# A change to a kernel

A Trainium2 kernel in raw Bass. Each change is traced through the code before it is run; then its result is given, and at the end why.

## The inputs

From the reference program:

~~~python
D_MODEL = 2048
BATCH = 1
SEQ = 512
DEPTH = 1
DEC_BATCH = 1
DEC_SEQ = 64
PAST_LEN = 512
CHUNK = 64
LEFT_CHUNKS = 8
ATT_WINDOW = LEFT_CHUNKS * CHUNK
BAND = ATT_WINDOW + CHUNK
D_ATT = D_MODEL // 2
D_SSM = D_MODEL - D_ATT
HEAD_DIM = 64
N_ATT_HEADS = D_ATT // HEAD_DIM
REL_CLIP = 2 * CHUNK
SSM_GROUP = 16
N_SSM_GROUPS = D_SSM // SSM_GROUP
SSM_STATE = 64
PEER_HEADS = 8
PEER_TOPK = 16
N_KEYS = 128
N_EXPERTS = N_KEYS * N_KEYS
PEER_DKEY = 256
PEER_DHALF = PEER_DKEY // 2
PEER_BLOCK = 128
DN_ALPHA = (2.0 * DEPTH) ** 0.25
DN_BETA = (8.0 * DEPTH) ** -0.25
LN_EPS = 1e-5
RMS_EPS = 1e-6
kernel_name = 'hybrid_stream_encoder_chunkattn_s5_peer_step'
~~~

The reference program's inputs, by name, type and shape:

~~~text
x_prompt: float32 [1, 512, 2048]
x_sample: float32 [1, 64, 2048]
cache_attn_k: float32 [1, 1, 512, 16, 64]
cache_attn_v: float32 [1, 1, 512, 16, 64]
state_ssm_re: float32 [1, 1, 64, 64]
state_ssm_im: float32 [1, 1, 64, 64]
w_in: float32 [1, 2048, 4096]
rel_bias: float32 [1, 16, 257]
norm_attn_g: float32 [1, 1024]
ssm_a_re: float32 [1, 64, 64]
ssm_a_im: float32 [1, 64, 64]
ssm_log_dt: float32 [1, 64]
ssm_b_re: float32 [1, 64, 64, 16]
ssm_b_im: float32 [1, 64, 64, 16]
ssm_c_re: float32 [1, 64, 16, 64]
ssm_c_im: float32 [1, 64, 16, 64]
ssm_d: float32 [1, 64, 16]
ssm_glu_w: float32 [1, 64, 16, 16]
ssm_glu_b: float32 [1, 64, 16]
norm_ssm_g: float32 [1, 1024]
w_out: float32 [1, 2048, 2048]
ln1_g: float32 [1, 2048]
ln1_b: float32 [1, 2048]
peer_wq: float32 [1, 2048, 2048]
peer_keys: float32 [1, 8, 2, 128, 128]
peer_u: float32 [1, 16384, 2048]
peer_v: float32 [1, 16384, 2048]
ln2_g: float32 [1, 2048]
ln2_b: float32 [1, 2048]
~~~

## The kernel

This version passes the check below. Parts that the changes do not touch are left out, as marked.

~~~python
import math
from contextlib import ExitStack
import numpy as np
import concourse.bass as bass
from concourse import mybir
F32 = mybir.dt.float32
U32 = mybir.dt.uint32
ALU = mybir.AluOpType
ACT = mybir.ActivationFunctionType
AX = mybir.AxisListType
P = 128
D = 2048
KT = D // P
TP, TS = 512, 64
T = TP + TS
CH = 64
H, DH = 16, 64
NPAIR = H // 2
REL = 128
EXT = 6 * P
BW = TP + P
GRP, SG, SN = 64, 16, 64
SL = 8
GP = GRP // 2
NW = SL + 1
PH, TOPK, NKEY = 8, 16, 128
KK = PH * TOPK
NA = TS + P
NB = T - NA
CA, CB = NA // SL, NB // SL
CSMP = TS // SL
# ... lines 32 to 35 left out
NGA = 2
# ... lines 37 to 39 left out
EB = 128
EC = 16
EAHEAD = 32
NE = 2 * KK
ALPHA = 2.0 ** 0.25
LN_EPS, RMS_EPS = 1e-5, 1e-6
NEG = -1e30
LOWEST = -3.0e38
HIGHEST = 3.0e38
MAGIC = 12582912.0
C1 = 6.28125
C2 = float(np.float32(2 * math.pi - C1))
C3 = float(np.float32(2 * math.pi - C1 - C2))
PI_IN = 3.1415925
W_U, W_Q, W_K, W_V, W_MIX, W_WQ = 0, 8, 16, 24, 32, 48
N_UA, N_VA, N_KA, N_QA = 0, 8, 16, 24
N_UB = [48, 49, 66, 67, 68, 69, 70, 71]
N_MA, N_WA = 32, 50
# ... lines 58 to 67 stand in the diff
        if first <= n < first + count:
            return w + n - first
    return W_U + N_UB.index(n)
ROWS = ([("u", 0, s) for s in range(STEPS[0])] + [("u", 1, s) for s in range(STEPS[1])]
        + [("v", 0, s) for s in range(STEPS[0])] + [("v", 1, s) for s in range(STEPS[1])]
        + [("u", 2, s) for s in range(KK)] + [("v", 2, s) for s in range(KK)]
        + [("v", 3, s) for s in range(KK)] + [("v", 4, s) for s in range(KK)])
R_V0 = STEPS[0] + STEPS[1]
R_V1 = R_V0 + STEPS[0]
R_U2 = R_V1 + STEPS[1]
R_V2 = R_U2 + KK
R_V3 = R_V2 + KK
R_V4 = R_V3 + KK
NR = len(ROWS)
SLOT_FROM = [0, 0, TOPK, TOPK, STEPS[0] + 6, R_U2 + 16]
def ring():
    held = [None] * len(SLOT_FROM)
    turns = [0] * len(SLOT_FROM)
    out = []
    for i in range(NR):
        free = [j for j in range(len(SLOT_FROM)) if i >= SLOT_FROM[j]]
        j = min(free, key=lambda j: (-1 if held[j] is None else held[j], j))
# ... lines 90 to 93 left out
PLACE = ring()
PARTS = [(0, 0, KK), (1, 0, KK // 2), (2, 0, KK // 2), (2, KK // 2, KK // 2)]
FIRST, LAST = [p[:2] for p in PARTS], [(t, lo + n) for t, lo, n in PARTS]
# ... lines 97 to 102 left out
class Chain:
    def __init__(self, eng, sem):
        self.eng, self.sem, self.n = eng, sem, 0
    def __call__(self, ins):
        ins.then_inc(self.sem, 1)
        self.n += 1
        self.eng.wait_ge(self.sem, self.n)
    def zero(self):
        if self.n:
            self.eng.sem_clear(self.sem)
        self.n = 0
def build(nc, a, o):
    ctx = ExitStack()
    with ctx:
        sem = lambda name: ctx.enter_context(nc.semaphore(name))
# ... lines 118 to 120 left out
        L = [low[:, 512 * j:512 * j + 512] for j in range(4)]
        def at(off, n, parts=P):
            return arena[0:parts, off:off + n]
        CONST, GWO, FO, WO, KO, VO, VSO, XO = 0, 768, 1792, 6656, 10752, 15360, 18432, 19456
# ... lines 125 to 137 left out
        kT = at(KO, 8 * T).rearrange("p (m t) -> p m t", m=8)
        vA = at(VO, 8 * NA).rearrange("p (m t) -> p m t", m=8)
# ... lines 140 to 142 left out
        uPA = at(H7, 8 * NA).rearrange("p (m s c) -> p m s c", m=8, s=SL)
        uPB = at(H1, 8 * NB).rearrange("p (m s c) -> p m s c", m=8, s=SL)
        U8A = at(43712, GRP * CA).rearrange("p (g c) -> p g c", g=GRP)
        U8B = at(H2, GRP * CB).rearrange("p (g c) -> p g c", g=GRP)
# ... lines 147 to 155 left out
        Gb = [at(FO + 256 * j, 256).rearrange("p (r k h) -> p r k h", r=2, k=SL) for j in range(2)]
        CAz = [at(FO + 512 + 288 * j, 288).rearrange("p (r n) -> p r n", r=2) for j in range(4)]
        tD = [at(FO + 3744 + 256 * j, 256).rearrange("p (r k h) -> p r k h", r=2, k=SL) for j in range(2)]
        tP = [at(FO + 4256 + 288 * j, 288).rearrange("p (r k h) -> p r k h", r=2, k=NW) for j in range(2)]
        GT = [at(FO + 2208 + 256 * j, 256) for j in range(4)]
        KE = [at(FO + 3232 + 256 * j, 256, SG) for j in range(2)]
# ... lines 162 to 167 left out
        relb = at(KO, 257, H)
        ext = at(KO + 320, EXT, H)
# ... lines 170 to 203 left out
        lane = lambda ab, k: ab[k // 8][:, k % 8, :]
        catA, catB = (qA, tokA), (qB, tokB)
        half = lambda ab, c: ab[c // 2][:, 4 * (c % 2):4 * (c % 2) + 4, :]
# ... lines 207 to 234 left out
        uscrA = nc.dram_tensor("u_scratch_a", [1024, SL, CA], F32).ap()
        uscrB = nc.dram_tensor("u_scratch_b", [1024, SL, CB], F32).ap()
        yscrA = nc.dram_tensor("y_scratch_a", [1024, SL, CA], F32).ap()
        yscrB = nc.dram_tensor("y_scratch_b", [1024, SL, CB], F32).ap()
        kext = nc.dram_tensor("kernel_scratch", [GRP, SG, 15 * SG], F32).ap()
        tscr = nc.dram_tensor("toeplitz_scratch", [GP, P, 2, P], F32).ap()
        cscr = nc.dram_tensor("c_scratch", [GP, P, 2, P], F32).ap()
        gscr = nc.dram_tensor("g_scratch", [GP, P, 2 * P], F32).ap()
        escr = nc.dram_tensor("distance_scratch", [H, EXT], F32).ap()
        mscr = nc.dram_tensor("bias_scratch", [H, P, BW], F32).ap()
        x1scr = nc.dram_tensor("x1_scratch", [NT, P, D], F32).ap()
        vscr = nc.dram_tensor("v_scratch", [2, P, D], F32).ap()
        ascr = nc.dram_tensor("expert_scratch", [EB * P * NSD, 1], F32).ap()
        ssm_in, consts_in, xa_in, xb_in = sem("ssm_in"), sem("consts_in"), sem("xa_in"), sem("xb_in")
        w_in = [sem(f"w_in{j}") for j in range(2)]
        slab_done, slab_out = sem("slab_done"), sem("slab_out")
        relb_in, ext_done, ext_stored, zero_done, zeros_stored, bias_done, mscr_made = (
            sem(n) for n in ("relb_in", "ext_done", "ext_stored", "zero_done", "zeros_stored", "bias_done",
                             "mscr_made"))
        dtx, sq_r, trig, tables = sem("dt_ready"), sem("angles_reduced"), sem("trig_done"), sem("ssm_tables")
        u_stored, u_moved = [[sem(f"{n}_{g}") for g in "ab"] for n in ("u_stored", "u_moved")]
        g_built, ca_built, gtr, gt_ready = (sem(n) for n in ("g_built", "ca_built", "g_transposed", "gt_ready"))
        ca_stored = [sem(f"ca_stored{j}") for j in range(4)]
        gt_stored = [sem(f"gt_stored{j}") for j in range(4)]
        ke_stored = [sem(f"ke_stored{j}") for j in range(2)]
        k_done, k_out, s_done, s_out = (sem(n) for n in ("k_done", "k_out", "s_done", "s_out"))
        g_in = [sem(f"g_in{j}") for j in range(8)]
        t_made = [sem(f"t_made{j}") for j in range(2)]
        h_ready = sem("h_ready")
        y_in = [sem(f"y_in{j}") for j in range(8)]
        y_done, y_out, y_stored, y_moved = (
            [sem(f"{n}_{g}") for g in "ab"] for n in ("y_done", "y_out", "y_stored", "y_moved"))
        kv_out, outs = sem("kv_out"), sem("outputs_stored")
        a_in = [sem(f"a_in{j}") for j in range(2)]
        vt_done, vt_out = sem("vt_done"), sem("vt_out")
        sc_done, mn_ready, ex_done, p_ready, pt_done, pt_out, o_done, o_out = (
            sem(n) for n in ("sc_done", "mn_ready", "ex_done", "p_ready", "pt_done", "pt_out", "o_done", "o_out"))
        gw_ready, yd_ready, gelu_done, gate_done, sig_done, gated = (
            sem(n) for n in ("gw_ready", "yd_ready", "gelu_done", "gate_done", "sig_done", "ssm_gated"))
        sq_ready, sq_used, rt_done, rs_used, cat_ready = (
            sem(n) for n in ("sq_ready", "sq_used", "rt_done", "rs_used", "cat_ready"))
        ln_in, xt_in, xin_free, mt_done, res_ready, var_ready, sd_ready, x1_ready = (
            sem(n) for n in ("ln_in", "xt_in", "xin_free", "mt_done", "res_ready", "var_ready", "sd_ready",
                             "x1_ready"))
        x1t_done, x1t_out, x1_stored = sem("x1t_done"), sem("x1t_out"), sem("x1_stored")
        keys_in, score_done, score_out = sem("keys_in"), sem("score_done"), sem("score_out")
        gx, ge, idx_ready = sem("gate_logits"), sem("gate_exp"), sem("idx_ready")
        placed = sem("x1_placed")
        got = [sem(f"row_got{j}") for j in range(len(SLOT_FROM))]
        used = sem("row_used")
        e_got = [sem(f"e_got{j}") for j in range(4)]
        dots_ready, act_ready, wts_ready = sem("dots_ready"), sem("act_ready"), sem("wts_ready")
        staged, v_stored = sem("v_staged"), sem("v_stored")
        x1p_in = sem("x1_p1_in")
        ud_in = [sem(f"ud_in{j}") for j in range(4)]
        ud_used, a_out = sem("ud_used"), sem("a_out")
        a_st = [sem(f"a_stored{j}") for j in range(4)]
        ln2_in, early_in, late_in = sem("ln2_in"), sem("early_sums_in"), sem("late_x1_in")
        var2, sd2, y_ready = sem("var2"), sem("sd2"), sem("y_ready")
# ... lines 294 to 299 stand in the diff
                for n in range(first, first + count):
                    if n >= 2:
                        sp.wait_ge(slab_done, n - 1)
                    sp.dma_start(wring[n % 2].rearrange("p k c -> p (k c)"), a["w"][slab_weight(n)]
                                 ).then_inc(w_in[n % 2], 16)
            def ca_store(g):
                sp.wait_ge(ca_built, g + 1)
                sp.dma_start(cscr[g], CAz[g % 4][:, :, SG:NW * SG]).then_inc(ca_stored[g % 4], 16)
            def gt_store(g):
                sp.wait_ge(gt_ready, g + 1)
                sp.dma_start(gscr[g], GT[g % 4]).then_inc(gt_stored[g % 4], 16)
            def y_tables(group, g):
                if g >= 8:
                    sp.wait_ge(y_done[group], g - 7)
                sp.wait_ge(t_made[g // 16], 16 * 16)
                sp.dma_start(Tt[g % 8].rearrange("p g n -> p (g n)"), tscr[g].rearrange("p g n -> p (g n)")
                             ).then_inc(y_in[g % 8], 16)
                sp.dma_start(CAy[g % 8], cscr[g]).then_inc(y_in[g % 8], 16)
            def pair_in(group, m):
                b = m % 2
                if m >= 2:
                    sp.wait_ge(o_done, (0, NUA)[group] + PER[group] * (m - 1))
                if group == 0:
                    sp.dma_start(cK[b], a["ck"][m]).then_inc(a_in[b], 16)
                    sp.dma_start(cV[b].rearrange("p k n -> p (k n)"), a["cv"][m]).then_inc(a_in[b], 16)
                    for hh in range(2):
                        sp.dma_start(MbS[b][64 * hh:64 * hh + 64], mscr[2 * m + hh, 0:TS, 0:T]).then_inc(a_in[b], 16)
                    sp.dma_start(MbA[b], mscr[2 * m:2 * m + 2].rearrange("h p c -> p h c")[:, :, TP:BW]
                                 ).then_inc(a_in[b], 16)
                else:
                    sp.dma_start(MbB[b], mscr[2 * m:2 * m + 2].rearrange("h p c -> p h c")).then_inc(a_in[b], 16)
            def tokens(t, xin):
                t0, n = TILES[t]
                for r0 in range(0, P, n):
# ... lines 334 to 349 stand in the diff
            gt_store(GP - 1)
            weights(N_VA + NDEALT + 2, 3)
            for q in range(4):
                sp.wait_ge(ca_stored[q], 16 * GP // 4)
            sp.wait_ge(tables, 1)
            for g in range(8):
                y_tables(0, g)
            weights(N_QA + 1, 1)
            sp.wait_ge(mscr_made, 16)
            for i in range(6):
                for g in range(8 + 4 * i, 12 + 4 * i):
                    y_tables(0, g)
                weights(N_QA + 2 + i, 1)
                if i < 2:
                    pair_in(0, i)
            sp.wait_ge(y_out[0], 2)
            for t in range(SL):
                sp.dma_start(yscrA.rearrange("(g h) s c -> s h g c", h=SG)[t],
                             U8A[t * SG:(t + 1) * SG]).then_inc(y_stored[0], 16)
            sp.wait_ge(slab_out, N_VA + 8)
            sp.dma_start(o["v_t"].rearrange("(m p) t -> p m t", p=P)[:, :, 0:NA], vA).then_inc(kv_out, 16)
            for m in range(2, NPAIR):
                pair_in(0, m)
            weights(N_MA, 2)
# ... lines 374 to 380 left out
            weights(N_MA + 2, 16)
            sp.wait_ge(xin_free, 1)
            tokens(1, xinA)
            weights(N_WA, 16)
            weights(N_UB[2], 6)
            weights(N_VB, 2)
# ... lines 387 to 395 left out
            weights(N_VB + 2, 4)
            for b in range(3):
                for g in range(8 * b + 8, 8 * b + 16):
                    g_table(g)
                weights(N_VB + 6 + b, 1)
# ... lines 401 to 403 left out
            weights(N_KB + 1, 7)
            for b in range(3):
                for g in range(8 * b + 8, 8 * b + 16):
                    y_tables(1, g)
                weights(N_QB + b, 1)
            weights(N_QB + 3, 3)
            sp.wait_ge(h_ready, 2)
            sp.dma_start(o["h"], last.rearrange("p s r g -> p (s r g)")).then_inc(outs, 16)
            sp.wait_ge(y_stored[1], 16 * SL * 4)
            sp.dma_start(yB, yscrB.rearrange("(m p) s c -> p m (s c)", p=P)).then_inc(y_moved[1], 16)
            weights(N_QB + 6, 2)
            sp.wait_ge(slab_out, N_QB)
            sp.dma_start(o["k_t"].rearrange("(m p) t -> p m t", p=P), kT).then_inc(kv_out, 16)
# ... lines 417 to 420 left out
            weights(N_MB, 2)
# ... lines 422 to 428 left out
            weights(N_MB + 2, 16)
            weights(N_WB + 2, 14)
# ... lines 431 to 449 left out
            for j in range(EB):
# ... lines 451 to 453 left out
                if j == EB - 12:
# ... lines 455 to 458 left out
            for j in range(EB - 4, EB):
                products_out(j)
            sp.wait_ge(ud_used, EB)
            for t in (3, 4):
                sp.dma_start(x1f[t], x1scr[t]).then_inc(late_in, 16)
            for t in range(NT):
                t0, n = TILES[t]
                sp.wait_ge(y_ready, t + 1)
                sp.dma_start(o["y"][t0:t0 + n, :], x1f[t][0:n]).then_inc(outs, 16)
            sp.wait_ge(outs, 16 * (NT + 1))
        @block.gpsimd
        def _(pool):
            link = Chain(pool, pool_chain)
            pool.wait_ge(ext_done, 1)
            pool.dma_start(escr, ext).then_inc(ext_stored, 16)
            pool.wait_ge(zero_done, 1)
            pool.dma_start(kext.rearrange("(g a) h n -> (a h) g n", a=8)[:, :, 0:7 * SG],
                           zer.rearrange("p (g n) -> p g n", g=8)).then_inc(zeros_stored, 16)
# ... lines 477 to 492 stand in the diff
                cvv = lambda t: t[:, g, :].unsqueeze(1).unsqueeze(1).to_broadcast([P, 2, NW, SG])
                if g >= 4:
                    pool.wait_ge(k_done, g - 3)
                    pool.wait_ge(ca_stored[g % 4], 16 * (g // 4))
                nc.gpsimd.tensor_tensor(tP[0], wv(WrNWi), cvv(Cr), ALU.mult)
                link(nc.gpsimd.tensor_tensor(tP[1], wv(NWiNWr), cvv(Ci), ALU.mult))
# ... lines 499 to 509 stand in the diff
            def gather(i):
                kind, t, s = ROWS[i]
                j, turn, before = PLACE[i]
                if i < KK:
                    if s % TOPK == 0:
                        pool.wait_ge(idx_ready, s // TOPK + 1)
                elif s == 0 and kind == "u" or i == R_V3 or i == R_V4:
                    pool.wait_ge(idx_ready, PH + t)
                if before is not None:
                    pool.wait_ge(used, before + 1)
                elif j < 4:
                    pool.wait_ge(placed, 1)
                    pool.wait_ge(x1_stored, 32)
                    if j >= 2:
                        pool.wait_ge(idx_ready, PH)
                elif j == 4:
# ... lines 526 to 529 left out
                pool.indirect_dma_start(
                    out=slot[j], out_offset=None, in_=a["peer_" + kind],
                    in_offset=bass.IndirectOffsetOnAxis(ap=idx[:, t * KK + s:t * KK + s + 1], axis=0)
                    ).then_inc(got[j], 16)
            def e_products(e):
# ... lines 535 to 537 left out
                pool.indirect_dma_start(
                    out=dots[:, 3 * KK + e:3 * KK + e + 1], out_offset=None, in_=ascr,
                    in_offset=bass.IndirectOffsetOnAxis(ap=idxe[:, e:e + 1], axis=0)).then_inc(e_got[q % 4], 16)
# ... lines 541 to 550 left out
            for b in range(4):
                pool.wait_ge(a_st[b], 16 * EB // 4)
# ... lines 553 to 560 left out
        def _(act):
# ... lines 562 to 566 left out
            act.dma_start(relb, a["rel_bias"]).then_inc(relb_in, 16)
            for name, dst in (("ident", ident), ("block", blk), ("iota", iota), ("ssm_d", dvec), ("glu_b", glub),
                              ("g_attn", gA), ("g_ssm", gS)):
                act.dma_start(dst, a[name]).then_inc(consts_in, 16)
            act.dma_start(glw, a["glu_w"].rearrange("p (m k) -> p m k", m=8)).then_inc(consts_in, 16)
            act.wait_ge(ssm_in, 16 * 9)
            nc.scalar.activation(dt, ldt, ACT.Exp).then_inc(dtx, 1)
            act.wait_ge(sq_r, 1)
            nc.scalar.activation(er, ta, ACT.Exp).then_inc(trig, 1)
            act.wait_ge(sq_r, 2)
            nc.scalar.activation(sinv, rn, ACT.Sin).then_inc(trig, 1)
            nc.scalar.activation(cosv, tb, ACT.Sin).then_inc(trig, 1)
            def out_of(n, dst, src, scale=None):
                act.wait_ge(slab_done, n + 1)
                if scale is None:
                    nc.scalar.copy(dst, src).then_inc(slab_out, 1)
                else:
# ... lines 584 to 601 stand in the diff
                    act.wait_ge(s_done, g - 3)
                    act.wait_ge(gt_stored[g % 4], 16 * (g // 4))
                nc.scalar.copy(GT[g % 4], gtp[g % 2]).then_inc(gt_ready, 1)
            def state_out(g):
                act.wait_ge(s_done, g + 1)
                nc.scalar.copy(HsA[:, :, g, 1:CA + 1],
                               L[2 + g % 2][:, 0:2 * CA].rearrange("p (r c) -> p r c", r=2)
                               ).then_inc(s_out, 1)
# ... lines 610 to 618 stand in the diff
                if g >= 2:
                    act.wait_ge(ke_stored[g % 2], 16 * (g // 2))
                nc.scalar.copy(KE[g % 2].rearrange("p (g n) -> p g n", g=2),
                               acc[0:SG, 0:1024].rearrange("p (g n) -> p g n", g=2)[:, :, 0:P]
                               ).then_inc(k_out, 1)
                if g >= 2:
                    state_out(g - 2)
                act.wait_ge(k_out, g + 1)
                act.dma_start(kext[2 * g:2 * g + 2].rearrange("g h n -> h g n")[:, :, 7 * SG:15 * SG],
                              KE[g % 2].rearrange("p (g n) -> p g n", g=2)).then_inc(ke_stored[g % 2], 16)
            state_out(GP - 2)
            state_out(GP - 1)
            k_last = lambda i: out_of(N_KA + i, kT[:, i, 0:NA], L[(N_KA + i) % 2][:, 0:NA])
            k_last(4)
            act.wait_ge(vt_done, 1)
            nc.scalar.copy(VsP, acc[:, 0:1024])
            nc.scalar.copy(VsS[0:TS], acc[0:TS, 1024:2048]).then_inc(vt_out, 1)
            for i in range(5, 8):
                k_last(i)
            def q_out(i):
                n = N_QA + i
                act.wait_ge(slab_done, n + 1)
                for hh in range(2):
                    h64 = slice(64 * hh, 64 * hh + 64)
# ... lines 643 to 645 left out
            for b in range(2):
# ... lines 647 to 649 left out
                for g2 in range(2):
                    ins = nc.scalar.copy(U8A.rearrange("p (g a) c -> p a g c", a=2)[:, g2, 16 * b:16 * b + 16, :],
                                         acc[:, 1024 * g2 + 512 * b:1024 * g2 + 512 * b + 16 * CA].rearrange(
# ... lines 653 to 676 left out
            def o_copy(group, m):
                act.wait_ge(o_done, (0, NUA)[group] + PER[group] * (m + 1))
                if group == 0:
                    src = L[(3, 0)[m % 2]]
                    for hh in range(2):
                        h64 = slice(64 * hh, 64 * hh + 64)
# ... lines 683 to 710 left out
            def slabs_out(first, count, dst, width):
                for i in range(count):
                    out_of(first + i, dst[:, i, :], L[(first + i) % 2][:, 0:width])
# ... lines 714 to 716 left out
            def ln1_out(t):
                t0, n = TILES[t]
                ab, base, banks = (catA, 0, L[2:4]) if t < NGA else (catB, NA, L[0:2])
                for c in range(4):
                    act.wait_ge(x1t_done, 4 * t + c + 1)
                    nc.scalar.copy(half(ab, c)[:, :, t0 - base:t0 - base + n],
# ... lines 723 to 735 left out
            def activated(k):
                t, lo, n = PARTS[k]
                act.wait_ge(dots_ready, k + 1)
                if k:
                    act.wait_ge(wts_ready, min(k, NGU))
                nc.scalar.activation(gl[:, lo:lo + n], dots[:, t * KK + lo:t * KK + lo + n], ACT.Gelu
                                     ).then_inc(act_ready, 1)
# ... lines 743 to 747 left out
            def products(lo, hi_):
                for j in range(lo, hi_):
                    act.wait_ge(ud_used, j + 1)
                    if j >= 4:
                        act.wait_ge(a_st[j % 4], 16 * (j // 4))
                    nc.scalar.copy(astg[j % 4], L[j % 4][:, 0:NSD]).then_inc(a_out, 1)
# ... lines 754 to 759 left out
                    act.wait_ge(slab_done, first + i + 1)
                    src = L[(first + i) % 2]
                    nc.scalar.copy(mixA[:, i, 0:TS], src[:, 0:TS])
                    nc.scalar.copy(mixA[:, i, TS:TS + NA], src[:, 0:NA]).then_inc(slab_out, 1)
            def even_out(t):
                act.wait_ge(used, R_V3 + KK * (t - NGU) + KK - 1)
                nc.scalar.copy(x1f[t], acc[:, :]).then_inc(halved, 1)
            mixed_a(N_MA)
            ln1_stats(0)
            u_out(N_UB[0], 0, uPB, NB)
            ln1_out(0)
            ln1_stats(1)
            u_out(N_UB[1], 1, uPB, NB)
            ln1_out(1)
            mixed_a(N_WA)
            scores(0)
# ... lines 776 to 787 stand in the diff
                act.wait_ge(s_done, GP + 4 * b + 4)
                nc.scalar.copy(HsB[:, :, 4 * b:4 * b + 4, 1:CB + 1].rearrange("p r g c -> p g r c"),
                               L[2 + b % 2][:, 0:8 * CB].rearrange("p (g r c) -> p g r c", g=4, r=2)
                               ).then_inc(s_out, 1)
                if b % 2:
                    i = b // 2 + 4
                    out_of(N_VB + i, vB[:, i, :], L[i % 2][:, 0:NB])
            gates(0)
            for i in range(6):
                out_of(N_KB + i, kT[:, i, NA:T], L[i % 2][:, 0:NB])
            for b in range(4):
                act.wait_ge(y_done[1], 8 * b + 8)
                nc.scalar.copy(U8B[:, 16 * b:16 * b + 16, :].rearrange("p (g a) c -> p a g c", a=2),
                               low[:, 1024:2048].rearrange("p (a n) -> p a n", a=2)[:, :, 0:8 * CB].rearrange(
                                   "p a (g c) -> p a g c", g=8)
                               ).then_inc(y_out[1], 1)
                if b < 2:
                    out_of(N_KB + 6 + b, kT[:, 6 + b, NA:T], L[b % 2][:, 0:NB])
                act.wait_ge(y_out[1], b + 1)
                for t in range(SL):
                    act.dma_start(yscrB.rearrange("(g h) s c -> s h g c", h=SG)[t][:, 16 * b:16 * b + 16, :],
                                  U8B[t * SG:(t + 1) * SG, 16 * b:16 * b + 16, :]).then_inc(y_stored[1], 16)
            for i in range(6):
                out_of(N_QB + i, qB[:, i, :], L[i % 2][:, 0:NB], DH ** -0.5)
            act.wait_ge(yd_ready, 2)
            nc.scalar.activation(yB, yB, ACT.Gelu).then_inc(gelu_done, 1)
            for i in range(6, 8):
                out_of(N_QB + i, qB[:, i, :], L[i % 2][:, 0:NB], DH ** -0.5)
# ... lines 816 to 835 left out
            for v in range(NUB):
# ... lines 837 to 846 left out
                if v == 30:
                    activated(0)
# ... lines 849 to 853 left out
            act.wait_ge(sq_used, 18)
            act.wait_ge(rs_used, 1)
            nc.scalar.activation(rsB, L[2][:, 0:NB], ACT.Sqrt, bias=eps_rms, scale=1.0 / 1024).then_inc(rt_done, 1)
            act.wait_ge(kv_out, 48)
            slabs_out(N_MB, 8, mixB, NB)
            activated(1)
            for i in range(8, 16):
                out_of(N_MB + i, mixB[:, i, :], L[i % 2][:, 0:NB])
            ln1_stats(2)
            ln1_stats(3)
            ln1_out(2)
            ln1_stats(4)
            ln1_out(3)
            ln1_out(4)
            slabs_out(N_WB, 16, mixB, NB)
            for t in range(NGA, NT):
# ... lines 870 to 883 stand in the diff
                nc.scalar.mul(x1f[t], x1f[t], ALPHA).then_inc(scaled, 1)
            chunk(0)
            chunk(1)
            ln2(2, 2)
            for c in range(NE // EC):
                if c == 8:
                    even_out(3)
                if c == 9:
                    ln2(3, 3)
                if c + 2 < NE // EC:
                    chunk(c + 2)
            even_out(4)
            ln2(4, 4)
        @block.vector
        def _(dve):
            link = Chain(dve, dve_chain)
# ... lines 900 to 905 left out
            link(nc.vector.tensor_copy(ext[:, 0:511], relb[:, 0:1].to_broadcast([H, 511])))
            nc.vector.tensor_copy(ext[:, 511:EXT], relb).then_inc(ext_done, 1)
# ... lines 908 to 937 left out
            bch = lambda t: t.unsqueeze(2).to_broadcast([P, GP, SG])
# ... lines 939 to 952 left out
            for k in range(1, SL):
# ... lines 954 to 960 left out
            def g_build(g):
                wv = lambda t: t[:, g, 0:SL].unsqueeze(1).unsqueeze(3).to_broadcast([P, 2, SL, SG])
                bv = lambda t: t[:, :, g, :].unsqueeze(2).to_broadcast([P, 2, SL, SG])
# ... lines 964 to 973 left out
            link(nc.vector.tensor_copy(mp(0, 0), w(Wr, SL)))
            link(nc.vector.tensor_copy(mp(1, 0), w(Wi, SL)))
# ... lines 976 to 1007 left out
            for _ in local_steps(HsA, CA // 8):
# ... lines 1009 to 1017 left out
            for m in range(8):
                ins = tt(GW[:, m, :].rearrange("p (g k) -> p g k", g=8),
                         glw[:, m, :].unsqueeze(1).to_broadcast([P, 8, SG]),
                         blk.rearrange("p (g k) -> p g k", g=8), ALU.mult)
            ins.then_inc(gw_ready, 1)
            def front(u):
# ... lines 1024 to 1028 left out
                if u in (0, NUA) or UNITS[u - 1][0] != m:
                    dve.wait_ge(a_in[b], 80 * (m // 2 + 1) if A else 80 * 4 + 16 * (m // 2 + 1))
                    link(nc.vector.memset(Mb[0:CH, :, P - CH:P] if A else Mb[0:CH, :, BW - CH:BW], NEG))
# ... lines 1032 to 1036 left out
                elif j == 0:
                    rows, keys, bias = P, P, Mb[:, hh, :]
                else:
                    rows, keys, bias = P, P * (j + 1), Mb[:, hh, TP - P * j:BW]
# ... lines 1041 to 1051 left out
            for u in range(NUA):
# ... lines 1053 to 1055 left out
                if u == 16:
                    dve.wait_ge(y_moved[0], 16)
                    for m in range(8):
                        ym = yA[:, NA * m:NA * m + NA]
                        ins = stt(ym, uPA[:, m].rearrange("p s c -> p (s c)"), dvec[:, m:m + 1], ym, ALU.mult, ALU.add)
# ... lines 1061 to 1071 left out
            for m in range(8):
                sc_ = lambda x: x.rearrange("p (s c) -> p s c", s=SL)
                ins = stt(tokA[:, m, :].rearrange("p (c s) -> p s c", s=SL), sc_(yA[:, NA * m:NA * m + NA]),
                          gS[:, m:m + 1], sc_(rsA[1]), ALU.mult, ALU.mult)
            ins.then_inc(cat_ready, 1)
            def ln1(t, xin, xhat, lng, lnb, src, between):
# ... lines 1078 to 1095 left out
                stt(x1s[t], xhat, lnr[:, 0:1], lnb, ALU.mult, ALU.add).then_inc(x1_ready, 1)
                dve.wait_ge(x1_ready, t + 1)
# ... lines 1098 to 1175 left out
            def weighted(k):
                t, lo, n = PARTS[k]
                dve.wait_ge(act_ready, k + 1)
                wv_ = wts[:, t * KK + lo:t * KK + lo + n]
                link(tt(wv_, wv_, gl[:, lo:lo + n], ALU.mult))
# ... lines 1181 to 1189 left out
            def one_row(i):
                kind, t, s = ROWS[i]
                j, turn, _ = PLACE[i]
# ... lines 1193 to 1198 left out
                if kind == "v" and (t, s) in FIRST:
                    weighted(FIRST.index((t, s)))
                if t >= NGU and s % EC == 0:
                    weighted_chunk((t - NGU) * (KK // EC) + s // EC)
                if i == R_V3:
                    dve.wait_ge(a_out, EB)
# ... lines 1205 to 1218 left out
                elif s < (2 if two else 1):
# ... lines 1220 to 1231 left out
                elif t == 2:
# ... lines 1233 to 1238 left out
            def rows(n=1):
                for _ in range(n):
# ... lines 1241 to 1275 left out
            for _ in local_steps(HsB, CB // 8):
# ... lines 1277 to 1288 left out
            for m in range(8):
                ym = yB[:, NB * m:NB * m + NB]
                ins = stt(ym, uPB[:, m].rearrange("p s c -> p (s c)"), dvec[:, m:m + 1], ym, ALU.mult, ALU.add)
# ... lines 1292 to 1307 left out
            for m in range(8):
                ins = stt(tokB[:, m, :].rearrange("p (c s) -> p s c", s=SL), sc_(yB[:, NB * m:NB * m + NB]),
# ... lines 1310 to 1362 left out
            s0 = slice(0, TS)
# ... lines 1364 to 1376 left out
        def _(pe):
            mm = nc.tensor.matmul
            def slab(n, rhs, width, between=None):
                pe.wait_ge(w_in[n % 2], 16 * (n // 2 + 1))
                if n >= 2:
                    pe.wait_ge(slab_out, n - 1)
                for k in range(KT):
                    ins = mm(L[n % 2][:, 0:width], wring[n % 2][:, k, :], rhs(k), start=k == 0, stop=k == KT - 1)
                    if k == KT - 1:
                        ins.then_inc(slab_done, 1)
                    elif between:
                        between(k)
            xa, xb = (lambda k: xA[:, k, :]), (lambda k: xB[:, k, :])
            pe.wait_ge(xa_in, 16)
            for m in range(8):
                slab(N_UA + m, xa, NA)
            pe.wait_ge(consts_in, 16 * 8)
            def g_turn(g):
                pe.wait_ge(g_built, g + 1)
                if g >= 2:
                    pe.wait_ge(gt_ready, g - 1)
                for r in range(2):
                    ins = nc.tensor.transpose(gtp[g % 2][:, P * r:P * r + P],
                                              Gb[g % 2][:, r].rearrange("p k h -> p (k h)"), ident)
                ins.then_inc(gtr, 1)
# ... lines 1402 to 1408 stand in the diff
                    for g2 in range(2):
                        ins = mm(L[2 + g % 2][hf(g2), CA * r:CA * r + CA], GT[g % 4][:, P * r + 64 * g2:P * r + 64 * g2 + 64],
                                 U8A[:, 2 * g + g2, :], start=True, stop=True)
# ... lines 1412 to 1419 stand in the diff
                if g:
                    pe.wait_ge(k_out, g)
                for g2 in range(2):
                    dst = acc[0:SG, 512 * g2:512 * g2 + P]
                    for r in range(2):
                        ins = mm(dst, Gb[g % 2][hf(g2), r, 0, :], CAz[g % 4][hf(g2), r, 0:P], start=r == 0, stop=r == 1)
                ins.then_inc(k_done, 1)
                if g >= 2:
                    state_in(g - 2)
            state_in(GP - 2)
            state_in(GP - 1)
            slab(N_KA + 4, xa, NA)
            pe.wait_ge(slab_out, N_VA + 8)
            pe.wait_ge(k_out, GP)
            pe.wait_ge(s_out, GP)
            pe.wait_ge(gt_ready, GP)
            for m in range(NPAIR):
                nc.tensor.transpose(acc[:, P * m:P * m + P], vA[:, m, TS:NA], ident)
                ins = nc.tensor.transpose(acc[0:TS, 1024 + P * m:1024 + P * m + P], vA[:, m, 0:TS], ident)
            ins.then_inc(vt_done, 1)
            for i in range(5, 8):
                slab(N_KA + i, xa, NA)
            pe.wait_ge(vt_out, 1)
            pe.wait_ge(h_ready, 1)
            def y_pair(group, g, dst, U8, Hs, width):
                pe.wait_ge(y_in[g % 8], 32 * (g // 8 + 1 + 4 * group))
                for g2 in range(2):
                    d = dst[g2]
                    mm(d, Tt[g % 8][:, g2, :], U8[:, 2 * g + g2, :], start=True, stop=False)
                    for r in range(2):
                        ins = mm(d, CAy[g % 8][hf(g2), r, :], Hs[hf(g2), r, g, 0:width], start=False, stop=r == 1)
                ins.then_inc(y_done[group], 1)
            def y_first(g):
                c0 = 512 * (g // 16) + CA * (g % 16)
                y_pair(0, g, [acc[:, 1024 * g2 + c0:1024 * g2 + c0 + CA] for g2 in range(2)], U8A, HsA, CA)
# ... lines 1455 to 1459 left out
            for i in range(8):
                slab(N_QA + i, xa, NA, four(4 * i))
            pe.wait_ge(y_out[0], 2)
            def score(u):
# ... lines 1464 to 1470 left out
                if j < 0:
                    sc = acc[:, 1024 * (u % 2):1024 * (u % 2) + T]
                    mm(sc[:, 0:TP], qS[:, m, :], cK[b], start=True, stop=True)
                    ins = mm(sc[:, TP:T], qS[:, m, :], kT[:, m, 0:TS], start=True, stop=True)
                elif j == 0:
                    ins = mm(acc[:, 1024 * (u % 2):1024 * (u % 2) + P], qA[hf(hh), m, TS:NA], kT[hf(hh), m, TS:NA],
                             start=True, stop=True)
                else:
                    n = P * (j + 1)
                    ins = mm(L[u % 2][:, 0:n], qB[hf(hh), m, P * (j - 1):P * j], kT[hf(hh), m, TS:TS + n],
# ... lines 1481 to 1496 left out
            def values(u):
# ... lines 1498 to 1515 left out
                else:
                    d = L[(3, 0)[m % 2]][hf(hh), P:2 * P] if A else L[3][hf(hh), P * (j - 1):P * j]
# ... lines 1518 to 1553 left out
            def turned(t, banks):
                pe.wait_ge(x1_ready, t + 1)
# ... lines 1556 to 1572 left out
            slab(N_MA, ca, NA, lambda k: pe.wait_ge(cat_ready, 2) if k == 7 else None)
            for i in range(1, 16):
                slab(N_MA + i, ca, NA)
            pe.wait_ge(slab_out, N_MA + 16)
            residual(0, mixA, 0, acc)
            pe.wait_ge(xb_in, 16)
            slab(N_UB[0], xb, NB)
            turned(0, L[2:4])
            pe.wait_ge(res_ready, 1)
            residual(1, mixA, 0, acc)
            slab(N_UB[1], xb, NB)
            turned(1, L[2:4])
            pe.wait_ge(x1t_out, 8)
            for i in range(16):
                slab(N_WA + i, ca, NA)
            pe.wait_ge(slab_out, N_WA + 16)
            pe.wait_ge(keys_in, 32)
            pe.wait_ge(res_ready, 2)
            scores(0, mixA, 0, keysA, acc)
            scores(1, mixA, 0, keysA, acc)
            for q in range(2, 8):
# ... lines 1594 to 1600 stand in the diff
                    pe.wait_ge(s_out, GP + b - 1)
                pe.wait_ge(g_in[g % 8], 16 * (g // 8 + 1))
                for r in range(2):
                    for g2 in range(2):
                        c0 = 2 * CB * (g % 4) + CB * r
                        ins = mm(L[2 + b % 2][hf(g2), c0:c0 + CB],
                                 GTb[g % 8][:, P * r + 64 * g2:P * r + 64 * g2 + 64], U8B[:, 2 * g + g2, :],
                                 start=True, stop=True)
                ins.then_inc(s_done, 1)
            def y_second(g):
                if g % 8 == 0 and g:
                    pe.wait_ge(y_out[1], g // 8)
                c0 = 1024 + CB * (g % 8)
                y_pair(1, g, [low[:, c0 + 512 * g2:c0 + 512 * g2 + CB] for g2 in range(2)], U8B, HsB, CB)
            def eight(pair, first):
                def between(k):
                    if k % 2 == 0:
                        pair(first + k // 2)
                return between
            for i in range(4):
                slab(N_VB + 4 + i, xb, NB, eight(s_pair, 8 * i))
            for i in range(6):
                slab(N_KB + i, xb, NB)
            pe.wait_ge(h_ready, 2)
            pe.wait_ge(s_out, GP + 8)
            for i in range(4):
                slab(N_KB + 6 + i, xb, NB, eight(y_second, 8 * i))
            pe.wait_ge(y_out[1], 4)
            for i in range(2, 8):
                slab(N_QB + i, xb, NB)
# ... lines 1631 to 1669 left out
            for i in range(16):
                slab(N_MB + i, cb, NB)
# ... lines 1672 to 1681 left out
            for i in range(16):
                slab(N_WB + i, cb, NB)
# ... lines 1684 to 1688 left out
            for j in range(EB):
# ... lines 1690 to 1699 left out
def _layouts(i):
    f = {k: np.asarray(v) for k, v in i.items()}
    tok = np.concatenate([f["x_sample"][0], f["x_prompt"][0]], axis=0)
    slab = lambda w: w.reshape(KT, P, -1, P).transpose(2, 1, 0, 3).reshape(-1, P, D)
    w_in = slab(f["w_in"][0])
    pair = lambda x: x.reshape(GP, 2 * SN).T
    pairh = lambda x: x.reshape(GP, 2 * SN, SG).transpose(1, 0, 2).reshape(P, GP * SG)
    feat = lambda x: x.reshape(8, P).T
    return {
        "x_a": tok.T[:, :NA], "x_b": tok.T[:, NA:], "x_tok": tok,
        "w": np.concatenate([w_in[24:], w_in[:24], slab(f["w_out"][0]), slab(f["peer_wq"][0])], axis=0),
# ... lines 1711 to 1717 left out
        "block": np.kron(np.eye(8, dtype=np.float32), np.ones((SG, SG), np.float32)),
# ... lines 1719 to 1721 left out
        "glu_w": f["ssm_glu_w"][0].reshape(8, P, SG).transpose(1, 0, 2).reshape(P, 8 * SG),
# ... lines 1723 to 1727 left out
        "ut": f["peer_u"][0].reshape(EB, P, KT, P).transpose(0, 3, 2, 1).reshape(EB, P, D),
        "tok_off": np.stack([np.arange(P), np.arange(P) + P], axis=1).astype(np.float32),
    }
def kernel(**inputs):
# ... lines 1732 to 1746 left out
    kv = lambda x, s: np.ascontiguousarray(x[:, s].T.reshape(1, 1, -1, H, DH))
    sa, pr = slice(0, TS), slice(TS, T)
# ... lines 1749 to 1751 left out
~~~

## The check

Each version is built for the chip and then run in the instruction-level simulator with its race detector on. The run must end, and the outputs must be finite and agree with the reference within bounds. A version can fail by a data race, a semaphore race, a deadlock, NaN or inf, wrong values, a read of memory that it has not written, or a refusal by the build. The simulator fills memory that was never written with NaN and refuses most reads of bytes that still belong to an earlier tile. The race detector takes semaphore waits and drains, with what follows from them, as order. Queue order serves between TensorE's matmuls and transposes, except in the row-tile case below; on another engine it does not order a compute instruction's write after an earlier compute instruction's read, whatever the distance. It also counts as data races, when nothing orders them, two engines on one PSUM bank and 32-partition quadrant, reads included; two matmuls from different row tiles of one tiling mode into one bank and quadrant; and two Pool instructions in which different Q7 cores both read or both write the same 16 partitions, the cores being counted from each operand's start partition. A wait on an engine's compute instruction covers its earlier compute instructions. Most reads of SBUF or PSUM bytes last written under another tensor's name are refused, padding included.

## Change 1, to the kernel above

~~~diff
--- before.py
+++ after.py
@@ -58,10 +58,8 @@
 N_VB, N_KB, N_QB = 72, 80, 88
 N_MB, N_WB = 96, 112
 NSLAB = 128
-DEALT = (0, 3, 6)
-NDEALT = len(DEALT) * GP // 8
-def dealt(g):
-    return len(DEALT) * (g // 8) + DEALT.index(g % 8) if g % 8 in DEALT else None
+DEALT = [0, 0, 5, 8, 10, 13, 16, 18, 21, 24, 26, 29]
+NDEALT = len(DEALT)
 def slab_weight(n):
     for first, w, count in ((N_UA, W_U, 8), (N_VA, W_V, 8), (N_KA, W_K, 8), (N_QA, W_Q, 8), (N_MA, W_MIX, 16), (N_WA, W_WQ, 16), (N_VB, W_V, 8),
                             (N_KB, W_K, 8), (N_QB, W_Q, 8), (N_MB, W_MIX, 16), (N_WB, W_WQ, 16)):
@@ -294,6 +292,15 @@
         scaled, halved = sem("x1_scaled"), sem("even_sum_out")
         dve_chain, act_chain, pool_chain = sem("dve_chain"), sem("act_chain"), sem("pool_chain")
         block = ctx.enter_context(nc.Block())
+        def toeplitz(eng, hf):
+            pairs = slice(GP // 2 * hf, GP // 2 * hf + GP // 2)
+            for b in range(2):
+                eng.wait_ge(ke_stored[b], 16 * 8 * (hf + 1))
+            for k in range(SL):
+                for g2 in range(2):
+                    eng.dma_start(tscr.rearrange("a (k h) g n -> g k h a n", k=SL)[g2, k][:, pairs, :],
+                                   kext.rearrange("(a g) h n -> g h a n", g=2)[g2, :, pairs, k * SG:k * SG + P]
+                                   ).then_inc(t_made[hf], 16)
         @block.sync
         def _(sp):
             def weights(first, count):
@@ -334,16 +341,19 @@
                     sp.dma_start(xin[r0:r0 + n], a["x_tok"][t0:t0 + n, :]).then_inc(xt_in, 16)
             sp.dma_start(xA, a["x_a"].rearrange("(k p) t -> p k t", p=P)).then_inc(xa_in, 16)
             weights(0, 10)
-            sp.wait_ge(u_stored[0], 16)
-            for k in range(SL):
-                sp.dma_start(U8A[k * SG:(k + 1) * SG],
-                             uscrA.rearrange("(g h) s c -> s h g c", h=SG)[SL - 1 - k]).then_inc(u_moved[0], 16)
             for g in range(GP):
-                if dealt(g) is not None:
-                    weights(N_VA + dealt(g) + 2, 1)
+                for i in range(NDEALT):
+                    if DEALT[i] == g:
+                        weights(N_VA + i + 2, 1)
                 if g:
                     ca_store(g - 1)
                     gt_store(g - 1)
+                if g == 4:
+                    sp.wait_ge(ext_stored, 16)
+                    sp.dma_start(mscr, bass.AP(tensor=escr.tensor, offset=P - 1, ap=[[EXT, H], [-1, P], [1, BW]])
+                                 ).then_inc(mscr_made, 16)
+                if g == 20:
+                    toeplitz(sp, 0)
                 if g == 12:
                     sp.dma_start(xB, a["x_b"].rearrange("(k p) t -> p k t", p=P)).then_inc(xb_in, 16)
             ca_store(GP - 1)
@@ -477,16 +487,6 @@
             pool.wait_ge(ext_stored, 16)
             pool.wait_ge(zeros_stored, 16)
             pool.sem_inc(bias_done, 1)
-            shifted = bass.AP(tensor=escr.tensor, offset=P - 1, ap=[[EXT, H], [-1, P], [1, BW]])
-            def toeplitz(hf):
-                pairs = slice(GP // 2 * hf, GP // 2 * hf + GP // 2)
-                for b in range(2):
-                    pool.wait_ge(ke_stored[b], 16 * 8 * (hf + 1))
-                for k in range(SL):
-                    for g2 in range(2):
-                        pool.dma_start(tscr.rearrange("a (k h) g n -> g k h a n", k=SL)[g2, k][:, pairs, :],
-                                       kext.rearrange("(a g) h n -> g h a n", g=2)[g2, :, pairs, k * SG:k * SG + P]
-                                       ).then_inc(t_made[hf], 16)
             pool.wait_ge(tables, 1)
             for g in range(GP):
                 wv = lambda t: t[:, :, g, :].unsqueeze(3).to_broadcast([P, 2, NW, SG])
@@ -499,11 +499,7 @@
                 link(nc.gpsimd.tensor_tensor(CAz[g % 4].rearrange("p r (k h) -> p r k h", k=NW), tP[0], tP[1], ALU.add))
                 pool.sem_inc(ca_built, 1)
                 link.zero()
-                if g == 4:
-                    pool.dma_start(mscr, shifted).then_inc(mscr_made, 16)
-                if g == 20:
-                    toeplitz(0)
-            toeplitz(1)
+            toeplitz(pool, 1)
             pool.wait_ge(y_stored[0], 16 * SL)
             pool.dma_start(yA.rearrange("p (m n) -> p m n", m=8), yscrA.rearrange("(m p) s c -> p m (s c)", p=P)
                            ).then_inc(y_moved[0], 16)
@@ -584,18 +580,25 @@
                     nc.scalar.activation(dst, src, ACT.Copy, scale=scale).then_inc(slab_out, 1)
             def u_out(n, m, dst, width):
                 out_of(n, dst[:, m], L[n % 2][:, 0:width].rearrange("p (c s) -> p s c", s=SL))
-            def u_store(group, uP, uscr, count):
+            def u_store(group, uP, uscr, count, lo, hi_):
                 act.wait_ge(slab_out, count)
-                act.dma_start(uscr.rearrange("(m p) s c -> p m (s c)", p=P),
-                              uP.rearrange("p m s c -> p m (s c)")).then_inc(u_stored[group], 16)
-            def u_move(group, uscr, U8):
-                act.wait_ge(u_stored[group], 16)
+                act.dma_start(uscr.rearrange("(m p) s c -> p m (s c)", p=P)[:, lo:hi_],
+                              uP[:, lo:hi_].rearrange("p m s c -> p m (s c)")).then_inc(u_stored[group], 16)
+            def u_move(group, uscr, U8, lo, hi_, part):
+                act.wait_ge(u_stored[group], 16 * (part + 1))
                 for k in range(SL):
-                    act.dma_start(U8[k * SG:(k + 1) * SG],
-                                  uscr.rearrange("(g h) s c -> s h g c", h=SG)[SL - 1 - k]).then_inc(u_moved[group], 16)
-            for m in range(8):
+                    act.dma_start(U8[k * SG:(k + 1) * SG, 8 * lo:8 * hi_],
+                                  uscr.rearrange("(g h) s c -> s h g c", h=SG)[SL - 1 - k][:, 8 * lo:8 * hi_]
+                                  ).then_inc(u_moved[group], 16)
+            for m in range(4):
                 u_out(N_UA + m, m, uPA, NA)
-            u_store(0, uPA, uscrA, 8)
+            u_store(0, uPA, uscrA, N_UA + 4, 0, 4)
+            for m in range(4, 7):
+                u_out(N_UA + m, m, uPA, NA)
+            u_move(0, uscrA, U8A, 0, 4, 0)
+            u_out(N_UA + 7, 7, uPA, NA)
+            u_store(0, uPA, uscrA, N_UA + 8, 4, 8)
+            u_move(0, uscrA, U8A, 4, 8, 1)
             def g_out(g):
                 act.wait_ge(gtr, g + 1)
                 if g >= 4:
@@ -610,9 +613,9 @@
             act.wait_ge(bias_done, 1)
             g_out(0)
             for g in range(GP):
-                i = dealt(g)
-                if i is not None:
-                    out_of(N_VA + i, vA[:, i] if i < 8 else kT[:, i - 8, 0:NA], L[(N_VA + i) % 2][:, 0:NA])
+                for i in range(NDEALT):
+                    if DEALT[i] == g:
+                        out_of(N_VA + i, vA[:, i] if i < 8 else kT[:, i - 8, 0:NA], L[(N_VA + i) % 2][:, 0:NA])
                 if g + 1 < GP:
                     g_out(g + 1)
                 act.wait_ge(k_done, g + 1)
@@ -776,12 +779,18 @@
             scores(1)
             act.wait_ge(score_out, 2)
             nc.scalar.copy(acc[:, :], x1s[0]).then_inc(placed, 1)
+            act.wait_ge(x1_ready, 2)
             for q in range(2, 8):
                 u_out(N_UB[q], q, uPB, NB)
-            u_store(1, uPB, uscrB, N_UB[7] + 1)
+                if q == 2:
+                    u_store(1, uPB, uscrB, N_UB[1] + 1, 0, 2)
+                elif q % 2:
+                    u_store(1, uPB, uscrB, N_UB[q] + 1, q - 1, q + 1)
+                else:
+                    u_move(1, uscrB, U8B, q - 4, q - 2, q // 2 - 2)
             out_of(N_VB, vB[:, 0, :], L[0][:, 0:NB])
-            act.wait_ge(x1_ready, 2)
-            u_move(1, uscrB, U8B)
+            for part in (2, 3):
+                u_move(1, uscrB, U8B, 2 * part, 2 * part + 2, part)
             for i in range(1, 4):
                 out_of(N_VB + i, vB[:, i, :], L[i % 2][:, 0:NB])
             for b in range(8):
@@ -870,14 +879,16 @@
                 scores(t)
             products(0, 40)
             gates(2)
-            products(40, 92)
+            products(40, 70)
             activated(2)
+            products(70, 92)
+            activated(3)
             products(92, 106)
-            activated(3)
             gates(3)
             gates(4)
-            products(106, EB)
+            products(106, EB - 2)
             ln2(0, 0)
+            products(EB - 2, EB)
             ln2(1, 1)
             act.wait_ge(late_in, 32)
             for t in (3, 4):
@@ -1402,7 +1413,7 @@
             hf = lambda g2: slice(64 * g2, 64 * g2 + 64)
             def state_in(g):
                 pe.wait_ge(gt_ready, g + 1)
-                pe.wait_ge(u_moved[0], 16 * SL)
+                pe.wait_ge(u_moved[0], 16 * SL * 2)
                 if g >= 2:
                     pe.wait_ge(s_out, g - 1)
                 for r in range(2):
@@ -1412,8 +1423,9 @@
                 ins.then_inc(s_done, 1)
             g_turn(0)
             for g in range(GP):
-                if dealt(g) is not None:
-                    slab(N_VA + dealt(g), xa, NA)
+                for i in range(NDEALT):
+                    if DEALT[i] == g:
+                        slab(N_VA + i, xa, NA)
                 if g + 1 < GP:
                     g_turn(g + 1)
                 pe.wait_ge(ca_built, g + 1)
@@ -1594,7 +1606,7 @@
                 slab(N_UB[q], xb, NB)
             for i in range(4):
                 slab(N_VB + i, xb, NB)
-            pe.wait_ge(u_moved[1], 16 * SL)
+            pe.wait_ge(u_moved[1], 16 * SL * 4)
             def s_pair(g):
                 b = g // 4
                 if g % 4 == 0 and b >= 2:
~~~

### Trace

1. Hunks in order.
 - `DEALT`/`NDEALT`: slab schedule over the 32 pairs becomes a list; `dealt()` is gone.
 - `toeplitz(eng, hf)` becomes shared: reads `kext`, writes `tscr`, sems `ke_stored`, `t_made`.
 - SP: U8A moves removed along with `sp.wait_ge(u_stored[0], 16)`. The `mscr` DMA is added at g==4 and `toeplitz(sp, 0)` at g==20.
 - Pool: loses those two and keeps `toeplitz(pool, 1)`.
 - ACT: `u_store`/`u_move` are split by m range. Group A has 2 parts, group B has 4. Sems `u_stored`, `u_moved`; buffers uPA/uPB, uscrA/uscrB, U8A/U8B.
 - ACT: dealt `out_of` loop; `x1_ready` wait moved up; order of `products`/`activated`/`ln2` changed.
 - PE: `u_moved[0]` waited at 256, `u_moved[1]` at 512; dealt slab loop.

2. Does the slab count still hold? Old NDEALT was 3*32//8 = 12, and the new list has 12 entries. `weights(0,10)` loads slabs 0..9. The list loads 10, 11 at g=0, then 12 at g=5, up to slab 21 at g=29. `weights(N_VA + NDEALT + 2, 3)` continues at 22. The sequence has no hole.

3. Can two slabs at g=0 lock up? PE runs `g_turn(0)`, slab 8 (needs `slab_out` 7) and slab 9 (needs 8), then `g_turn(1)`. ACT runs `g_out(0)`, `out_of(8)`, `out_of(9)`, then `g_out(1)`. SP's weights(10) wants `slab_done` 9 and weights(11) wants 10; slabs 8 and 9 depend on nothing later on SP. At g=29, weights(21) waits `slab_done` 20, i.e. slab 19. PE needs pool's `ca_built` 29 (pair 28) before reaching it; pool at 28 needs `ca_store(24)`, issued at SP g=25. No cycle.

4. SP `mscr` at g==4: `escr` is written by pool's DMA with `ext_stored` +16, and SP waits `ext_stored` 16 itself. Later readers in `pair_in` come after `sp.wait_ge(mscr_made, 16)`. Ordered.

5. `toeplitz(sp, 0)` at g==20: waits `ke_stored[b]` ≥ 128, the eight stores of g=0,2..14 (and 1..15). Could the store of g=16 help meet that wait? ACT writes KE for g=16 only after `ke_stored[0]` ≥ 16*8 = 128, so one store per semaphore is in flight. The zero half of `kext` is ordered through `bias_done`, which ACT waits on before any KE store. Pairs 0..15 are groups 0..31, exactly the stores awaited. Can SP hang here? `ca_store(19)` and `gt_store(19)` are already issued, so pool and ACT can pass g=15. The pool half waits 256, all stores.

6. Group A parts. ACT issues `u_store(..., 0, 4)` after `slab_out` ≥ 4. It then copies m=4..6, and `u_move(..., 0, 4, 0)` waits `u_stored[0]` ≥ 16. Only one store has been issued at that point; the second, for m 4..8, comes after this move. The second move waits 32, all issued. Slices: `8*lo:8*hi_` is 0:32 and 32:64 of 64 groups, and each m is 128 rows = 8 groups of 16. `u_moved[0]` totals 2*8*16 = 256, as PE waits. Sound.

7. Group B, by hand. q=2: `u_out`, then `u_store(..., N_UB[1]+1, 0, 2)`: store S0, `u_stored[1]` +16. q=3: `u_out`, `u_store(..., 2, 4)`: store S1, +16 on the same semaphore. q=4: `u_out`, `u_move(..., 0, 2, 0)`, whose wait is `act.wait_ge(u_stored[group], 16 * (part + 1))` = 16. Between the issue of S0 and S1 the only wait is on `slab_out`, not `u_stored[1]`.

8. Does S0's completion have to precede S1's? Both go out on ACT's queue. The Trainium skill's DMA page says completion is not FIFO per issuing engine. It also says that with two DMAs in flight on one semaphore, the later one's early engine increments can fill the count the earlier one's wait asks for. So 16 can be made of S0 and S1 increments together, or of S1's alone.

9. Could something indirect finish S0 before S1 is issued? S1's issue follows `u_out(N_UB[3])`, which waits `slab_done` from PE. PE's slab 67 depends on `w_in` and `slab_out`; no printed line there waits on `u_stored[1]`. SP's weights wait on `slab_done`. Nothing closes it.

10. Consequences. The move reads `uscrB` groups 0..15 while S0 may still be writing them, so a data race on `uscrB` follows from the same ambiguity. q=5 issues S2 (4..6), and q=6 waits 32 with S2 in flight: the same fault. q=7 issues S3, and the wait of 48 for part 2 has S3 in flight. Only the wait of 64 is unambiguous.

11. Does the rest of group B hold? Parts are `q // 2 - 2` = 0, 1 at q=4, 6, then 2, 3; ranges 0:2, 2:4, 4:6, 6:8. `u_moved[1]` reaches 4*8*16 = 512, as PE waits. The earlier `x1_ready` 2 wait is already implied by `ln1_out(1)`, so it cannot block. The first U8B write follows q=3's `slab_out` ≥ 68, which covers ACT's earlier `placed` copy.

12. ACT tail: `ln2(0, 0)` now precedes the last two `products`, while DVE waits `a_out` EB at R_V3. Whether DVE gives `var2` for tile 0 before that row lies in left-out lines. The same holds for the position of `dots_ready` in `activated(3)`. Neither is decided here, and both are later in the run.

13. Weighing: the group A split, SP Toeplitz and slab deal are ordered by the lines quoted. The group B split makes `u_stored[1]` ≥ 16 a wait that increments of two unordered stores can meet, independent of timing, and it comes before the unseen tail. The data race on `uscrB` is its result, so the forecast is that the detector names the semaphore race at that wait.

Verdict before the run: it fails with a semaphore race (chance of passing: 7 in 100).

### Result

The version failed with a semaphore race.

~~~text
SemaphoreRace: Activation (I-6917) waits for semaphore $120 u_stored_b >= 16, which can be met by Activation (I-6909) (incremented it to 16) and also by Activation (I-6913) (incremented it to 32): on hardware the wait may pass after either.
~~~

## Trying a fix

Step 8 found it: I-6917 is part 0's wait for 16, I-6909 the store of m 0 to 2, I-6913 that of m 2 to 4. Step 10 names the later twins, 32 and 48. Each odd-q store must therefore wait for its predecessors.

~~~diff
--- before.py
+++ after.py
@@ -786,4 +786,5 @@
                     u_store(1, uPB, uscrB, N_UB[1] + 1, 0, 2)
                 elif q % 2:
+                    act.wait_ge(u_stored[1], 16 * (q // 2))
                     u_store(1, uPB, uscrB, N_UB[q] + 1, q - 1, q + 1)
                 else:
~~~

At q of 3, 5 and 7 the new waits ask for 16, 32 and 48, the sum of all stores issued so far, so each can be met. Every later increment then follows those that the moves count. The added waits rest only on earlier DMAs and close no cycle. The main risk is a hidden fault: ln2(0, 0) now precedes the last two products, and its DVE side is left out. Chance of passing: 77 in 100.

The patched version passed the check.

The pass confirms that the odd-q waits remove the race in the simulator; the patched version was not run on a chip. They cure it with more order than needed: each later group 1 store waits for the earlier ones, so their overlap is given up. "must therefore wait" is too strong: a semaphore for each part would also serve. The forecast's `ln2(0, 0)` risk, resting on left-out lines, did not appear.

## Why change 1 failed

A wait for a count of DMA increments is safe against an increment that it does not count only when that increment is ordered after the wait, or after the increments that it does count. The Trainium skill's DMA page gives the ground: completion is not FIFO per issuing engine. Before the change one store fed one wait of 16. On a chip the move could read `uscrB` groups 0..15 before their store lands; not run.

The trace in hindsight. The forecast was right, and steps 7 and 8 decided it.

Step 7 has a false sentence. It says that between the issue of S0 and S1 "the only wait is on `slab_out`", but `u_out` at q=3 goes through `out_of`, which also waits for `slab_done`, as step 9 itself says. Neither wait is on `u_stored[1]`, so the conclusion of step 7 stands.

Step 12 left the order of `ln2(0, 0)` and `activated(3)` open on left-out lines; the patched version keeps that order and passes, which settles it for the simulator. The message does not report the data race on `uscrB` that step 10 infers from the same fault; the patched version passes without one.

To carry over. When several DMAs share a semaphore and a wait counts only some of them, list which of the others may already be in flight at that wait; give those a semaphore of their own, or order them after the wait, as group A's second store is, or after the DMAs that the wait counts, as the patch does.
